# A change to a kernel

A Trainium2 kernel in Tile. Each change is traced through the code before it is run; then its result is given, and at the end why.

## The inputs

From the reference program:

~~~python
D_MODEL = 1024
BATCH = 1
SEQ = 256
DEPTH = 2
N_META = 16
A_HEAD_DIM = 64
A_W = D_MODEL // 2
A_HEADS = A_W // A_HEAD_DIM
IDX_HEADS = 8
IDX_DIM = 64
TOPK_MAX = 256
B_HEAD_DIM = 64
B_HALF = B_HEAD_DIM // 2
B_W = D_MODEL // 4
B_HEADS = B_W // B_HEAD_DIM
C_HEAD_DIM = 64
C_W = D_MODEL // 4
C_HEADS = C_W // C_HEAD_DIM
RET_CHUNK = 128
ROPE_BASE = 10000.0
REL_BUCKETS = 32
REL_MAX_DIST = 128
D_FF = 4 * D_MODEL
Q_BLOCK = 128
EPS = 1e-6
IN_SIZES = (A_W, A_W, A_W, IDX_HEADS * IDX_DIM, IDX_DIM, IDX_HEADS, B_W, B_W, B_W, C_W, C_W, C_W, C_W)
IN_COLS = sum(IN_SIZES)
kernel_name = 'hybrid_dsa_diff_retention_block'
_first_inputs = setup_inputs
_narrow_inputs = setup_inputs
_drawn_inputs = setup_inputs
def setup_inputs(seed: int = 0) -> dict:
    key = jax.random.key(seed)
    ks = jax.random.split(key, 16)
    def nrm(k, shape, scale):
        return jax.random.normal(k, shape, jnp.float32) * scale
    return {
        'x': nrm(ks[0], (BATCH, SEQ, D_MODEL), 1.0),
        'meta': nrm(ks[1], (N_META, D_MODEL), 1.0),
        'rel_bias': nrm(ks[2], (REL_BUCKETS, A_HEADS + B_HEADS), 0.5),
        'w_in': nrm(ks[3], (DEPTH, D_MODEL, IN_COLS), D_MODEL ** -0.5),
        'norm_mix': 1.0 + nrm(ks[4], (DEPTH, D_MODEL), 0.01),
        'diff_lambda': nrm(ks[5], (DEPTH, 4, B_HALF), 0.1),
        'diff_norm': 1.0 + nrm(ks[6], (DEPTH, B_HEAD_DIM), 0.01),
        'ret_norm': 1.0 + nrm(ks[7], (DEPTH, C_W), 0.01),
        'w_out': nrm(ks[8], (DEPTH, D_MODEL, D_MODEL), 0.5 * D_MODEL ** -0.5),
        'norm_ff': 1.0 + nrm(ks[9], (DEPTH, D_MODEL), 0.01),
        'w_ff1': nrm(ks[10], (DEPTH, D_MODEL, D_FF), D_MODEL ** -0.5),
        'w_ff2': nrm(ks[11], (DEPTH, D_FF, D_MODEL), 0.5 * D_FF ** -0.5),
        'final_norm': 1.0 + nrm(ks[12], (D_MODEL,), 0.01),
    }
def setup_inputs(seed=0):
    import zlib
    import numpy as np
    out = dict(_first_inputs(seed))
    spreads = {}
    factors = {'norm_mix': 4.444,
     'diff_norm': 8.0,
     'ret_norm': 8.0,
     'norm_ff': 6.019,
     'final_norm': 5.776}
    for name, (base, spread) in spreads.items():
        noise = np.random.default_rng([zlib.crc32(name.encode()), seed]).standard_normal(out[name].shape)
        drawn = base * np.exp(spread * noise) if base else spread * noise
        out[name] = jnp.asarray(drawn.astype(out[name].dtype))
    for name, factor in factors.items():
        out[name] = (out[name] * factor).astype(out[name].dtype)
    return out
def setup_inputs(seed=0):
    out = dict(_narrow_inputs(seed))
    wider = {'diff_norm': 11.67, 'ret_norm': 4.11, 'norm_ff': 3.48, 'final_norm': 6.5}
    for name, times in wider.items():
        mean = out[name].mean()
        out[name] = (mean + times * (out[name] - mean)).astype(out[name].dtype)
    return out
def setup_inputs(seed=0):
    import zlib
    import numpy as np
    out = dict(_drawn_inputs(seed))
    spreads = {}
    factors = {}
    for name, (base, spread) in spreads.items():
        noise = np.random.default_rng([zlib.crc32(name.encode()), seed]).standard_normal(out[name].shape)
        drawn = base * np.exp(spread * noise) if base else spread * noise
        out[name] = jnp.asarray(drawn.astype(out[name].dtype))
    for name, factor in factors.items():
        out[name] = (out[name] * factor).astype(out[name].dtype)
    return out
~~~

## The kernel

This version passes the check below. Parts that the changes do not touch are left out, as marked.

~~~python
import math
from contextlib import ExitStack
import concourse.bass as bass
import concourse.tile as tile
from concourse import mybir
from concourse._compat import with_exitstack
F = mybir.dt.float32
R = mybir.dt.float32r
AF = mybir.ActivationFunctionType
OP = mybir.AluOpType
AX = mybir.AxisListType
D = 1024
SEQ = 256
NM = 16
T = SEQ + NM
DEPTH = 2
EPS = 1e-6
FILL = 2.0 ** 126
MARK = -3.0e38
TOPK = min(256, SEQ // 4)
NBUCKET = 32
N_IN, N_OUT, N_F1, N_F2 = 31, 8, 32, 32
N_UNITS = N_IN + N_OUT + N_F1 + N_F2
C_ID, C_ONES, C_COS, C_SIN, C_NEG, C_DEC, C_DECM, C_EXP = 0, 128, 256, 528, 800, 1072, 2608, 2880
C_M2, C_M4, C_ALL = 2896, 2928, 2992
P_MIX, P_FF, P_DN, P_RN = 0, 16, 32, 34
P_ALL = 38
PHASES = ("evac", "none", "quarter", "half", "most", "all")
PLACES = {
    "i_head": (33, 34, 36, 40, 46, 45, 52, 46),
    "i_round": (55, 57, 62, 64, 74, 77, 86, 91),
    "i_mask": (94,),
    "b_pair": (70, 87),
    "b_norm": (78, 79, 95, 98),
    "b_keys": (80, 83, 96, 101),
    "b_keys2": (92, 95, 104, 110),
    "a_bias": (96, 98, 107, 113, 131, 132, 140, 145),
    "a_pair": (105, 116, 134, 148),
    "a_norm": (109, 110, 119, 127, 137, 144, 155, 156),
    "a_keys": (117, 122, 127, 138, 145, 154, 163, 168),
    "b_values": (86,),
    "b_meta": (115,),
    "e_wi2": (28,),
    "r_pv": (124, 167),
    "r_norm": (125, 171),
    "r_scale": (129, 179),
    "r_out": (142, 181),
    "rot_tables": (99,),
    "c_pair": (158, 163),
    "c_values": (139,),
    "c_meta": (162,),
    "a_meta": (169,),
    "b_first": (91,),
    "b_soft": (74, 84),
    "a_soft": (124, 136),
    "a_pv": (175, 181, 187, 195),
    "factor": (17, 18, 23),
    "block_factors": (27,),
}
AFTER = {
    "e_ki": 24,
    "e_wi": 14,
    "e_qi": 8,
    "e_mul": 6,
    "b_split": 6,
    "e_v": 6,
    "e_v2": 10,
    "a_v": 10,
    "e_rot": 9,
    "e_gate": 7,
    "e_gate2": 13,
    "e_relu": 10,
    "e_split": 10,
    "e_ff": 6,
    "f_norm": 10,
    "e_out": 7,
    "o_norm": 12,
    "square": 26,
}
LAST_FFN = [(1, j) for j in range(4)]
for _k in range(28):
    LAST_FFN += [(2, _k), (1, _k + 4)]
LAST_FFN += [(2, _k) for _k in range(28, 32)]
NRAW = 6
POOL_LO = (5, 6, 7, 8, 10, 11, 12, 13, 14, 15, 16, 17, 20, 24, 28, 34, 36)
LATE_LO = (1, 13, 15, 18, 30, 35, 36, 37, 38)
@with_exitstack
def block_kernel(ctx: ExitStack, tc: tile.TileContext, W, hin, cst, onehot, rbe, par, fin, dlam, out):
    nc = tc.nc
    ctx.enter_context(tc.manual_schedule())
    V, S, G, PE = nc.vector, nc.scalar, nc.gpsimd, nc.tensor
    const = ctx.enter_context(tc.tile_pool(name="const", bufs=1))
    wpool = ctx.enter_context(tc.tile_pool(name="wpool", bufs=4))
    ckp = ctx.enter_context(tc.tile_pool(name="ckp", bufs=16))
    work = ctx.enter_context(tc.tile_pool(name="work", bufs=1))
    small = ctx.enter_context(tc.tile_pool(name="small", bufs=3))
    dram = ctx.enter_context(tc.tile_pool(name="dram", bufs=1, space=bass.MemoryType.DRAM))
    pmm = ctx.enter_context(tc.tile_pool(name="pmm", bufs=4, space=bass.MemoryType.PSUM))
    pat = ctx.enter_context(tc.tile_pool(name="pat", bufs=4, space=bass.MemoryType.PSUM))
    def ck(shape, dt, name):
        return ckp.tile(shape, dt, name=name, tag="ck")
    def att():
        return pat.tile([128, 512], F, name="att", tag="att")
    def acc_bank():
        return pmm.tile([128, 512], F, name="mm", tag="mm")
    def wk(shape, name, dt=F):
        return work.tile(shape, dt, name=name)
    def ta(name, shape=(128, T)):
        return work.tile(list(shape), F, name=name, tag="ta", bufs=9)
    def tb(name, shape=(128, 416)):
        return work.tile(list(shape), F, name=name, tag="tb", bufs=7)
    events = {}
    def at(slot, phase, f, *a):
        events.setdefault((slot, phase), []).append((f, a))
    def fire(slot, phase):
        for f, a in events.pop((slot, phase), []):
            f(*a)
    def place(slot, p, f, *a):
        at(slot + p // 6, PHASES[p % 6], f, *a)
    raws, split = {}, {}
    def load(i, parts=1):
        if i >= DEPTH * N_UNITS or i in raws:
            return
        raw = wpool.tile([128, 8, 128], F, name="raw", bufs=NRAW)
        n = 8 // parts
        for a in range(parts):
            nc.sync.dma_start(raw[:, a * n:a * n + n], W[i // N_UNITS, i % N_UNITS][:, a * n:a * n + n])
        raws[i] = raw
    def to_hi(i, parts=1, eng=None):
        if i >= DEPTH * N_UNITS or ("hi", i) in split:
            return
        raw = raws[i]
        hi = wpool.tile([128, 8, 128], R, name="hi")
        n = 8 // parts
        for a in range(parts):
            p = slice(a * n, a * n + n)
            if eng is G:
                G.tensor_scalar(hi[:, p], raw[:, p], 1.0, 0.0, OP.mult, OP.add)
            else:
                S.activation(hi[:, p], raw[:, p], AF.Copy)
        split["hi", i] = hi
    def to_lo(i, parts=1, which=None):
        if which is None and (i >= DEPTH * N_UNITS or ("lo", i) in split):
            return
        raw, hi = raws[i], split["hi", i]
        lo = split["lo", i] if which == 1 else wpool.tile([128, 8, 128], R, name="lo")
        n = 8 // parts
        eng = G if i % N_UNITS in POOL_LO else V
        for a in range(parts) if which is None else (which,):
            p = slice(a * n, a * n + n)
            eng.tensor_tensor(lo[:, p], raw[:, p], hi[:, p].bitcast(F), OP.subtract)
        split["lo", i] = lo
    def mm(ps, wt, xs, ks, first=True, last=True):
        hi, lo = wt
        for j, k in enumerate(ks):
            xh, xl = xs(k)
            PE.matmul(ps, hi[:, k, :], xh, start=first and j == 0, stop=False)
            PE.matmul(ps, hi[:, k, :], xl, start=False, stop=False)
            PE.matmul(ps, lo[:, k, :], xh, start=False, stop=last and j == len(ks) - 1)
    def first_pair(cols, xs):
        ps = acc_bank(), acc_bank()
        wt = [(split.pop(("hi", i)), split.pop(("lo", i))) for i in range(2)]
        for k in range(8):
            for i in range(2):
                mm(ps[i][:, cols[i]], wt[i], xs, (k,), k == 0, k == 7)
            if k == 3:
                to_hi(3)
        for i in range(2):
            for p in PHASES:
                fire(i, p)
            to_hi(i + 3)
            to_lo(i + 2)
            load(i + NRAW + 2)
        return ps
    def slot(i, ps, cols, xs, first=True, last=True, ks=tuple(range(8)), then=None):
        fire(i, "evac")
        fire(i, "none")
        if ps is None:
            ps = acc_bank()
        wt = split.pop(("hi", i)), split.pop(("lo", i))
        mm(ps[:, cols], wt, xs, ks[:2], first, False)
        fire(i, "quarter")
        mm(ps[:, cols], wt, xs, ks[2:4], False, False)
        if then is None:
            if i % N_UNITS != N_IN + 1:
                to_hi(i + 3)
            if i % N_UNITS not in LATE_LO:
                to_lo(i + 2)
            load(i + NRAW + 2)
        fire(i, "half")
        if then is None:
            to_lo(i + 2)
        else:
            then()
        mm(ps[:, cols], wt, xs, ks[4:6], False, False)
        fire(i, "most")
        mm(ps[:, cols], wt, xs, ks[6:], False, last)
        fire(i, "all")
        return ps, wt
    h = const.tile([128, 8, T], F, name="h")
    uh = const.tile([128, 8, T], R, name="uh")
    ul = const.tile([128, 8, T], R, name="ul")
    pr = const.tile([128, P_ALL], F, name="pr")
    cs = const.tile([128, C_ALL], F, name="cs")
    for i in range(2):
        raws[i] = wpool.tile([128, 8, 128], F, name="raw", bufs=NRAW)
    for a in (0, 4):
        for i in range(2):
            nc.scalar.dma_start(raws[i][:, a:a + 4], W[0, i][:, a:a + 4])
    warm = const.tile([128, 1], F, name="warm")
    V.memset(warm, 0.0)
    S.activation(warm, warm, AF.Exp)
    z = const.tile([128, 128], F, name="z")
    G.memset(z, 0.0)
    idle = att()
    for _ in range(12):
        PE.matmul(idle[:, :128], z, z, start=True, stop=True)
    for a in range(0, 8, 2):
        nc.sync.dma_start(h[:, a:a + 2, :], hin[:, a:a + 2, :])
# ... lines 220 to 235 left out
    nb = const.tile([128, 12, T], F, name="nb")
    vbdT = const.tile([128, 8, 128], F, name="vbdT")
    kbdT = const.tile([128, 2, 32], F, name="kbdT")
    kmA = const.tile([128, 4, 32], F, name="kmA")
    kmB = const.tile([128, 2, 64], F, name="kmB")
    smT = const.tile([128, 2, T], F, name="smT")
    ss = const.tile([128, 12], F, name="ss")
    lam = const.tile([128, DEPTH], F, name="lam")
    dns = const.tile([128, DEPTH], F, name="dns")
    linit = [0.8 - 0.6 * math.exp(-0.3 * l) for l in range(DEPTH)]
    sacc = {}
    def norm_in(k, q0, gcol):
        g = pr[:, gcol + k:gcol + k + 1]
        S.activation(uh[:, k, q0:], h[:, k, q0:], AF.Copy, scale=g)
        V.scalar_tensor_tensor(ul[:, k, q0:], h[:, k, q0:], g, uh[:, k, q0:].bitcast(F), OP.mult, OP.subtract)
    def norm_sq(k, q0, eng, part=0):
        if k == 0:
            sacc.clear()
        sq = ta("sq") if part in sacc else tb("sacc", (128, T)) if part else wk([128, T], "sacc")
        S.activation(sq[:, q0:], h[:, k, q0:], AF.Square)
        if part in sacc:
            eng.tensor_tensor(sacc[part][:, q0:], sacc[part][:, q0:], sq[:, q0:], OP.add)
        else:
            sacc[part] = sq
    def token_factor(q0):
        starts = (16, 144, 0) if q0 == 0 else (16, 144)
        n = len(starts)
        ps = att()
        for b, t0 in enumerate(starts):
            for part in range(len(sacc)):
                PE.matmul(ps[:, b:b + 1], sacc[part][:, t0:t0 + 128], ones[:, 0:1],
                          start=part == 0, stop=part == len(sacc) - 1)
        v = small.tile([128, 3], F, name="nv")
        V.tensor_scalar(v[:, :n], ps[:, :n], 1.0 / D, EPS, OP.mult, OP.add)
        r = small.tile([128, 3], F, name="nr")
        G.tensor_tensor(r[:, :n], v[:, :n], nhalf[:, :n], OP.pow)
        return r
    bcast = {}
    def factor_to_rows(s, key, q0, squared):
        def one():
            bcast["r"] = token_factor(q0)
        def two():
            r, dg = bcast["r"], ta("dg")
            bcast["dg"] = dg
            for b in range(2):
                S.activation(dg[:, 16 + 128 * b:144 + 128 * b], ident, AF.Copy, scale=r[:, b:b + 1])
            if q0 == 0:
                S.activation(dg[:, 0:16], ident[:, 0:16], AF.Copy, scale=r[:, 2:3])
        def square():
            pb = att()
            PE.matmul(pb[:, q0:T], ones, sacc[0][:, q0:], start=True, stop=True)
            bc = work.tile([128, T], F, name="bc", bufs=2)
            V.tensor_scalar(bc[:, q0:], pb[:, q0:T], 1.0 / D, EPS, OP.mult, OP.add)
            V.reciprocal(bc[:, q0:], bc[:, q0:])
            bcast[key] = bc
        def three():
            pb = att()
            PE.matmul(pb[:, q0:T], ones, bcast["dg"][:, q0:T], start=True, stop=True)
            bc = work.tile([128, T], F, name="bc", bufs=2)
            S.activation(bc[:, q0:], pb[:, q0:T], AF.Copy)
            bcast[key] = bc
# ... lines 297 to 302 left out
    split["hi", 1] = wpool.tile([128, 8, 128], R, name="hi")
    for k in range(8):
        norm_in(k, 0, P_MIX)
        if k in (1, 5):
            p = slice(k - 1, k + 3)
            S.activation(split["hi", 1][:, p], raws[1][:, p], AF.Copy)
            for i in range(2):
# ... lines 310 to 316 left out
    def late_constants(a, z):
        nc.scalar.dma_start(cs[:, a:z], cst[:, a:z])
    at(14, "half", late_constants, C_COS, C_NEG)
    at(20, "half", late_constants, C_DEC, C_EXP)
    def clear():
        for z in (vbdT, smT[64:128]):
            G.memset(z, 0.0)
        G.memset(ss, 1.0)
    at(4, "none", clear)
    def bias_rows():
        oh = tb("oh", (NBUCKET + 1, 400))
        nc.scalar.dma_start(oh, onehot)
        rb = wk([NBUCKET + 1, 12], "rb")
        nc.scalar.dma_start(rb, rbe)
        dl = tb("dl", (128, DEPTH, 2, 2, 32))
        nc.scalar.dma_start(dl.rearrange("p a b c d -> p (a b c d)"),
                          bass.AP(tensor=dlam.tensor, offset=dlam.offset, ap=[[0, 128], [1, DEPTH * 128]]))
        bcast["oh"], bcast["rb"], bcast["dl"] = oh, rb, dl
    def bias_table():
        ps = att()
        PE.matmul(ps[:12, :400], bcast["rb"], bcast["oh"], start=True, stop=True)
        row = tb("row", (12, 400))
        V.tensor_copy(row, ps[:12, :400])
        bcast["row"] = row
    def bias_write():
        row = bcast["row"]
        scr = dram.tile([32, 12, 400], F, name="scr")
        nc.scalar.dma_start(scr.rearrange("p h c -> h p c"), row[:, None, :].to_broadcast([12, 32, 400]))
        bcast["scr"] = scr[:]
    def bias_read(a, h0, n):
        s = bcast["scr"]
        nc.scalar.dma_start(nb[32 * a:32 * a + 32, h0:h0 + n],
                            bass.AP(tensor=s.tensor, offset=s.offset + 127 - 32 * a + 400 * h0,
                                    ap=[[4799, 32], [400, n], [1, T]]))
    def lambdas():
        dl = bcast["dl"]
        pd = tb("pd", (128, DEPTH * 2, 32))
        V.tensor_tensor(pd, dl[:, :, :, 0, :].rearrange("p a b d -> p (a b) d"),
                        dl[:, :, :, 1, :].rearrange("p a b d -> p (a b) d"), OP.mult)
        sd = small.tile([128, DEPTH, 2], F, name="sd", bufs=1)
        V.tensor_reduce(sd.rearrange("p a b -> p (a b)"), pd, AX.X, OP.add)
        S.activation(sd, sd, AF.Exp)
        V.tensor_tensor(lam, sd[:, :, 0], sd[:, :, 1], OP.subtract)
        for l in range(DEPTH):
            V.tensor_scalar(lam[:, l:l + 1], lam[:, l:l + 1], linit[l], None, OP.add)
            V.tensor_scalar(dns[:, l:l + 1], pr[:, P_DN + l:P_DN + l + 1], 1.0 - linit[l], None, OP.mult)
    at(1, "none", bias_rows)
# ... lines 364 to 368 left out
    at(6, "half", lambdas)
    T0 = slice(0, 144)
    T1 = slice(144, 416)
    def meta_cols(x):
        return x[:, 0:288].rearrange("p (t c) -> p t c", t=2)[:, :, 0:16]
    def mixer(l):
# ... lines 375 to 377 left out
        st = {}
        key = ("bc", l)
        factor_to_rows(b, key, 0, False)
        def block_factors():
            for n, mask in ((2, mask2), (4, mask4)):
                f = small.tile([128, n, 16], F, name="bf%d" % n, bufs=1)
                V.tensor_tensor(f, mask, bcast[key][:, None, 0:16].to_broadcast([128, n, 16]), OP.mult)
                st["bf", n] = f
        def blocks_of(dst, ps, n):
            V.tensor_tensor(dst.rearrange("p (a c) -> p a c", a=n), ps[:, None, 0:16].to_broadcast([128, n, 16]),
                            st["bf", n], OP.mult)
        def e_ki(ps):
            bc = bcast[key]
            f = att()[:, :T]
            k2 = ck([128, 2, T], R, "ki")
            kh, kl = k2[:, 0], k2[:, 1]
            V.tensor_tensor(f[64:128], ps[64:128, :T], bc[64:128], OP.mult)
            V.tensor_tensor(kh[64:128], ps[64:128, :T], bc[64:128], OP.mult)
            S.activation(kh[0:64], f[64:128], AF.Copy)
            for r in (slice(64, 128), slice(0, 64)):
                V.tensor_tensor(kl[r], f[64:128], kh[64:128].bitcast(F), OP.subtract)
            st["ki"] = kh, kl
        def e_wi(ps):
            wiT = wk([8, T], "wiT")
            S.activation(wiT, ps[0:8, :T], AF.Copy, scale=8.0 ** -0.5 * 64.0 ** -0.5)
            st["wiT"] = wiT
        def e_wi2():
            pw = att()
            for t in range(2):
                PE.transpose(pw[:, t * 8:t * 8 + 8], st["wiT"][:, 16 + 128 * t:144 + 128 * t], ident[:8, :8])
            wi = small.tile([128, 2, 8], F, name="wi", bufs=1)
            V.tensor_copy(wi, pw[:, :16].rearrange("p (t h) -> p t h", t=2))
            st["wi"] = wi
        def e_qi(ps, m):
            if m % 2 == 0:
                st["qi", m // 2] = ck([128, 4, T], R, "qi")
            for a in range(2):
                x = st["qi", m // 2][:, 2 * (m % 2) + a]
                r, o = slice(64 * a, 64 * a + 64), slice(64 - 64 * a, 128 - 64 * a)
                S.activation(x[r, NM:], ps[r, NM:T], AF.Copy)
                V.tensor_tensor(x[o, NM:], ps[r, NM:T], x[r, NM:].bitcast(F), OP.subtract)
        def e_mul(ps, name, m, n, n0, scale=None):
            bc = bcast[key]
            if name not in st:
                st[name] = ck([128, n, T], F, name)
            o = st[name][:, m, n0:]
            if scale is None:
                V.tensor_tensor(o, ps[:, n0:T], bc[:, n0:], OP.mult)
                if first:
                    blocks_of(kmA[:, m], ps, 2)
            else:
                V.scalar_tensor_tensor(o, ps[:, n0:T], scale, bc[:, n0:], OP.mult, OP.mult)
        def b_split(ps, name, m, n0, scale):
            if name not in st:
                st[name] = ck([128, 2, T], F, name)
            V.scalar_tensor_tensor(st[name][:, m, n0:], ps[:, n0:T], scale, bcast[key][:, n0:], OP.mult, OP.mult)
            if first and name == "kb":
                blocks_of(kmB[:, m], ps, 4)
        def e_v(ps, name, c0, vs):
            vt = ta("vt")
            S.activation(vt, ps[:, :T], AF.Copy)
            c = 32 * (vs if vs < 4 else vs % 2)
            blocks_of(vbdT[:, vs, c:c + 32], ps, 2)
            st["vt", vs] = vt
        def e_v2(name, c0, vs):
            vt = st.pop(("vt", vs))
            if name not in st:
                st[name] = ck([128, 2, 512], F, name)
            pt = att()
            for t in range(2):
                PE.transpose(pt[:, t * 128:t * 128 + 128], vt[:, 16 + 128 * t:144 + 128 * t], ident)
            for t in range(2):
                S.activation(st[name][:, t, c0:c0 + 128], pt[:, t * 128:t * 128 + 128], AF.Copy,
                             scale=bcast["r"][:, t:t + 1])
        def rot_tables():
            st["cosr"] = wk([128, T], "cosr")
            st["sinr"] = wk([128, T], "sinr")
            V.tensor_tensor(st["cosr"], cos, bcast[key], OP.mult)
            V.tensor_tensor(st["sinr"], sin, bcast[key], OP.mult)
        def e_rot(ps, name, m, n0):
            if name not in st:
                st[name] = ck([128, 2, T], F, name)
            x, y = ta("ra"), ta("ry")
            V.tensor_tensor(x[:, n0:], ps[:, n0:T], st["cosr"][:, n0:], OP.mult)
            for q in range(4):
                i, o = 32 * q, 32 * (q ^ 1)
                V.tensor_tensor(y[o:o + 32, n0:], ps[i:i + 32, n0:T], st["sinr"][i:i + 32, n0:], OP.mult)
            G.tensor_tensor(st[name][:, m, n0:], x[:, n0:], y[:, n0:], OP.add)
            if name == "kr":
                G.tensor_tensor(kbdT[:, m].rearrange("p (a c) -> p a c", a=2),
                                st[name][:, m, None, 0:16].to_broadcast([128, 2, 16]), mask2, OP.mult)
        def e_gate(ps, m):
            if m == 0:
                st["sil"] = ck([128, 2, T], F, "sil")
            x, e = ta("gx"), ta("ge")
            V.tensor_tensor(x[:, q0:], ps[:, q0:T], bcast[key][:, q0:], OP.mult)
            S.activation(e[:, q0:], x[:, q0:], AF.Exp, scale=-1.0)
            st["g", m] = (x, e)
        def e_gate2(m):
            x, e = st.pop(("g", m))
            V.tensor_scalar(e[:, q0:], e[:, q0:], 1.0, None, OP.add)
            V.reciprocal(e[:, q0:], e[:, q0:])
            V.tensor_tensor(st["sil"][:, m, q0:], x[:, q0:], e[:, q0:], OP.mult)
        def i_head(hd):
            if hd == 0:
                st["acc"] = wk([128, 416], "acc")
            acc = st["acc"]
            ps = att()
            q = st["qi", hd // 4][:, hd % 4]
            for sl, c, n in ((T0, 16, 144), (T1, 144, 272)):
                for i, k in enumerate(st["ki"]):
                    PE.matmul(ps[:, sl], q[:, c:c + 128], k[:, :n], start=i == 0, stop=i == 1)
            rl = ps[:, :416]
            S.activation(rl, rl, AF.Relu)
            for t, sl in enumerate((T0, T1)):
                base = acc[:, sl] if hd else (cneg[:, 128:272] if t == 0 else cneg)
                V.scalar_tensor_tensor(acc[:, sl], rl[:, sl], st["wi"][:, t, hd:hd + 1], base, OP.mult, OP.add)
        def i_round(_):
            acc = st["acc"]
            m8 = [small.tile([128, 8], F, name="m8") for _ in range(2)]
            for m, sl in zip(m8, (T0, T1)):
                V.max(m, acc[:, sl])
            for m, sl in zip(m8, (T0, T1)):
                V.match_replace(acc[:, sl], m, acc[:, sl], MARK)
        def i_mask():
            st["mask"] = wk([128, 416], "mask")
            V.tensor_scalar(st["mask"], st["acc"], -2.0e38, FILL, OP.is_ge, OP.mult)
        def softmax_parts(ps, t, bias0, bias1, mn, sm, e=None):
            V.tensor_tensor_reduce(t[:, T0], ps[:, T0], bias0, 1.0, 3.0e38, OP.add, OP.min, mn[:, 0:1])
            V.tensor_tensor_reduce(t[:, T1], ps[:, T1], bias1, 1.0, 3.0e38, OP.add, OP.min, mn[:, 1:2])
            e = t if e is None else e
            S.activation(e[:, T0], t[:, T0], AF.Exp, bias=mn[:, 0:1], scale=-1.0, accum_out=sm[:, 0:1])
            S.activation(e[:, T1], t[:, T1], AF.Exp, bias=mn[:, 1:2], scale=-1.0, accum_out=sm[:, 1:2])
        def to_keys(p, dst):
            pt = att()
            for a, c in enumerate((16, 160, 288)):
                PE.transpose(pt[:, a * 128:a * 128 + 128], p[:, c:c + 128], ident)
            S.activation(dst, pt[:, :384], AF.Copy)
        def meta_softmax(name, plan, q, km, bias):
            tiles = km.shape[1]
            per = 8 // tiles
            x = {}
            def two():
                ps = att()
                for i in range(tiles):
                    PE.matmul(ps[:16, i * per * 16:(i + 1) * per * 16], st[q][:, i, 0:16], km[:, i, :],
                              start=True, stop=True)
                t = ta("mt", (16, 8, 16))
                if bias.ndim == 4:
                    V.tensor_tensor(t.rearrange("p (h a) c -> p h a c", a=2),
                                    ps[:16, :128].rearrange("p (h a c) -> p h a c", a=2, c=16), bias, OP.add)
                else:
                    V.tensor_tensor(t, ps[:16, :128].rearrange("p (h c) -> p h c", c=16), bias, OP.add)
                mn = small.tile([16, 8], F, name="mmn", bufs=1)
                V.tensor_reduce(mn, t, AX.X, OP.min)
                G.tensor_tensor(t, t, mn[:, :, None].to_broadcast([16, 8, 16]), OP.subtract)
                S.activation(t, t, AF.Exp, scale=-1.0)
                x["t"] = t
            def three():
                t = x["t"]
                sm = small.tile([16, 8], F, name="msm", bufs=1)
                V.tensor_reduce(sm, t, AX.X, OP.add)
                V.reciprocal(sm, sm)
                G.tensor_tensor(t, t, sm[:, :, None].to_broadcast([16, 8, 16]), OP.mult)
                st[name] = t
            for p, f in zip(PLACES[plan], (two, three)):
                place(b, p, f)
        def meta_v(name, vs, n):
            vb = att()
            for i in range(n):
                PE.transpose(vb[:, 128 * i:128 * i + 128], vbdT[:, vs + i, :], ident)
            st[name] = ta("vm", (128, n, 128))
            S.activation(st[name], vb[:, :n * 128].rearrange("p (i c) -> p i c", i=n), AF.Copy)
        def a_bias(hd):
            t = tb("ap")
            G.tensor_tensor(t[:, T0], st["mask"][:, T0], nb[:, hd, 128:272], OP.add)
            G.tensor_tensor(t[:, T1], st["mask"][:, T1], nb[:, hd, :], OP.add)
            st["a", hd] = t
        def a_pair(m):
            banks = [att() for _ in range(2)]
            for sl, c, n in ((T0, 16, 144), (T1, 144, 272)):
                for a, ps in enumerate(banks):
                    r = slice(64 * a, 64 * a + 64)
                    PE.matmul(ps[:, sl], st["qa"][r, m, c:c + 128], st["ka"][r, m, 0:n], start=True, stop=True)
            for a, ps in enumerate(banks):
                hd = 2 * m + a
                t = st["a", hd]
                mn = small.tile([128, 2], F, name="mn")
                sm = small.tile([128, 2], F, name="sm")
                softmax_parts(ps, t, t[:, T0], t[:, T1], mn, sm)
                st["as", hd] = sm
        def a_norm(hd):
            t, sm = st["a", hd], st.pop(("as", hd))
            V.reciprocal(sm, sm)
            for a, sl in enumerate((T0, T1)):
                S.activation(t[:, sl], t[:, sl], AF.Copy, scale=sm[:, a:a + 1])
        def a_keys(hd):
            if hd == 0:
                st["pm"] = wk([128, 2, 8, 16], "pm")
                st["pT"] = []
            if hd % 2 == 0:
                st["pT"].append(ck([128, 2, 384], F, "pT"))
            t = st.pop(("a", hd))
            S.activation(st["pm"][:, :, hd, :], meta_cols(t), AF.Copy)
            to_keys(t, st["pT"][hd // 2][:, hd % 2, :])
        def a_meta():
            pt = att()
            for t in range(2):
                PE.transpose(pt[:, 16 + 128 * t:144 + 128 * t],
                             st["pm"][:, t].rearrange("p h c -> p (h c)"), ident)
            if first:
                PE.transpose(pt[:, 0:16], st["ameta"].rearrange("p h c -> p (h c)"), ident[:16, :16])
            st["pmT"] = wk([128, T], "pmT")
            S.activation(st["pmT"][:, q0:], pt[:, q0:T], AF.Copy)
            st["oh"][0] = ck([128, 4, T], R, "oh0")
            st["ol"][0] = ck([128, 4, T], R, "ol0")
        def a_v(i):
            meta_v(("va", i), i, 1)
        def a_pv(i):
            ps = att()
            vb = st.pop(("va", i))[:, 0, :]
            PE.matmul(ps[:, q0:T], vb, st["pmT"][:, q0:], start=True, stop=False)
            for a in range(2):
                o = slice(64 * a, 64 * a + 64)
                f = slice(128 * i + 64 * a, 128 * i + 64 * a + 64)
                pT = st["pT"][i][:, a, :]
                PE.matmul(ps[o, 144:T], st["va"][:, 1, f], pT[:, 256:384], start=False, stop=False)
                PE.matmul(ps[o, 16:T], st["va"][:, 0, f], pT[:, 0:256], start=False, stop=True)
            oh, ol = st["oh"][0][:, i, q0:], st["ol"][0][:, i, q0:]
            S.activation(oh, ps[:, q0:T], AF.Copy)
            V.tensor_tensor(ol, ps[:, q0:T], oh.bitcast(F), OP.subtract)
        def b_pair(m):
            if m == 0:
                st["oh"] = [None, ck([128, 4, T], R, "oh1")]
                st["ol"] = [None, ck([128, 4, T], R, "ol1")]
            banks = [att(), acc_bank(), att(), acc_bank()]
            for sl, c, n in ((T0, 16, 144), (T1, 144, 272)):
                for g, ps in enumerate(banks):
                    r = slice(32 * g, 32 * g + 32)
                    PE.matmul(ps[:, sl], st["qb"][r, m, c:c + 128], st["kb"][r, m, 0:n], start=True, stop=True)
            for a in range(2):
                hd = 2 * m + a
                mn = small.tile([128, 4], F, name="bmn")
                sm = small.tile([128, 4], F, name="bsm")
                p = [tb("bp") for _ in range(2)]
                for c in range(2):
                    softmax_parts(banks[2 * a + c], p[c], nb[:, 8 + hd, 128:272], nb[:, 8 + hd, :],
                                  mn[:, 2 * c:2 * c + 2], sm[:, 2 * c:2 * c + 2], None if c else banks[2 * a])
                st["b", hd] = (p, sm, banks[2 * a])
        def b_norm(hd):
            p, sm, _ = st["b", hd]
            V.reciprocal(sm, sm)
            V.tensor_scalar(sm[:, 2:4], sm[:, 2:4], lam[:, l:l + 1], None, OP.mult)
            for t, sl in enumerate((T0, T1)):
                G.tensor_scalar(p[1][:, sl], p[1][:, sl], sm[:, 2 + t:3 + t], 0.0, OP.mult, OP.add)
        def b_keys(hd):
            (w, p1), sm, e = st.pop(("b", hd))
            for t, sl in enumerate((T0, T1)):
                V.scalar_tensor_tensor(w[:, sl], e[:, sl], sm[:, t:t + 1], p1[:, sl], OP.mult, OP.subtract)
            if hd == 0:
                st["wm"] = wk([128, 2, 4, 16], "wm")
                st["wT"] = []
            if hd % 2 == 0:
                st["wT"].append(ck([128, 2, 384], F, "wT"))
            S.activation(st["wm"][:, :, hd, :], meta_cols(w), AF.Copy)
            st["w", hd] = w
        def b_keys2(hd):
            to_keys(st.pop(("w", hd)), st["wT"][hd // 2][:, hd % 2, :])
        def b_first():
            p4 = st["bmeta"].rearrange("p (h a) c -> p h a c", a=2)
            w = ta("mw", (16, 4, 16))
            V.tensor_scalar(w, p4[:, :, 1, :], lam[:16, l:l + 1], None, OP.mult)
            V.tensor_tensor(w, p4[:, :, 0, :], w, OP.subtract)
            st["bmeta"] = w
        def b_values():
            meta_v("vb", 4, 2)
        def b_meta():
            pt = att()
            for t in range(2):
                PE.transpose(pt[:64, 16 + 128 * t:144 + 128 * t],
                             st["wm"][:, t].rearrange("p h c -> p (h c)"), ident)
            if first:
                PE.transpose(pt[:64, 0:16], st["bmeta"].rearrange("p h c -> p (h c)"), ident[:16, :16])
            S.activation(smT[0:64, 0, q0:], pt[:64, q0:T], AF.Copy)
        def c_pair(m):
            banks = [att() for _ in range(2)]
            for o, k0, c0, n in ((0, 16, 16, 256), (256, 144, 144, 128)):
                for a, ps in enumerate(banks):
                    r = slice(64 * a, 64 * a + 64)
                    PE.matmul(ps[:, o:o + n], st["kr"][r, m, k0:k0 + 128], st["qr"][r, m, c0:c0 + n],
                              start=True, stop=True)
            sT = ck([128, 2, 384], F, "sT")
            st.setdefault("sT", []).append(sT)
            for a, ps in enumerate(banks):
                V.tensor_tensor(sT[:, a, :], ps[:, :384], dec[:, 2 * m + a, :], OP.mult)
        def c_values():
            meta_v("vc", 6, 2)
        def c_meta():
            ps = att()
            for i in range(2):
                PE.matmul(ps[32 * i:32 * i + 32, q0:T], kbdT[:, i, :], st["qr"][:, i, q0:],
                          start=True, stop=True)
            V.tensor_tensor(smT[0:64, 1, q0:], ps[0:64, q0:T], decm[0:64, q0:], OP.mult)
        def r_pv(w):
            o = acc_bank()
            om = att() if first else None
            vball = st[("vb", "vc")[w]]
            x4 = st[("wT", "sT")[w]]
            for i in range(2):
                vb = vball[:, i, :]
                for t in range(2):
                    c0 = t * 256 + i * 128
                    PE.matmul(o[:, c0:c0 + 128], smT[:, w, 16 + 128 * t:144 + 128 * t], vb, start=True, stop=False)
                    for a in range(2):
                        hd = 2 * i + a
                        f = slice(256 * w + 64 * hd, 256 * w + 64 * hd + 64)
                        c = slice(c0 + 64 * a, c0 + 64 * a + 64)
                        x = x4[i][:, a, :]
                        PE.matmul(o[:, c], x[:, 128 * t:128 * t + 128], st["vbc"][:, 0, f],
                                  start=False, stop=t == 0 and a == 1)
                        if t:
                            PE.matmul(o[:, c], x[:, 256:384], st["vbc"][:, 1, f], start=False, stop=a == 1)
                if first:
                    PE.matmul(om[:16, i * 128:i * 128 + 128], smT[:, w, 0:16], vb, start=True, stop=True)
            st["o", w] = (o, om)
        def r_norm(w):
# ... lines 704 to 706 left out
            S.activation(sq, o, AF.Square)
            V.tensor_reduce(ss[:, 0:8], sq.rearrange("p (g d) -> p g d", d=64), AX.X, OP.add)
            if first:
                sqm = ta("hsqm", (16, 256))
                S.activation(sqm, om[:16, :256], AF.Square)
                V.tensor_reduce(ss[:16, 8:12], sqm.rearrange("p (g d) -> p g d", d=64), AX.X, OP.add)
            v = small.tile([128, 12], F, name="hv", bufs=1)
            V.tensor_scalar(v[:, :n], ss[:, :n], 1.0 / 64, EPS, OP.mult, OP.add)
            G.tensor_tensor(v[:, :n], v[:, :n], nhalf[:, :n], OP.pow)
            st["r", w] = v
# ... lines 717 to 729 left out
        def r_out(w):
            on, onm = st.pop(("on", w))
            for i in range(2):
                pt = att()
                for t in range(2):
                    PE.transpose(pt[:, 16 + 128 * t:144 + 128 * t],
# ... lines 736 to 752 left out
        units += [("kb", m) for m in range(2)] + [("qb", m) for m in range(2)] + [("vb", m) for m in range(2)]
        units += [("ka", m) for m in range(4)] + [("qa", m) for m in range(4)]
        units += [("vc", m) for m in range(2)] + [("kr", m) for m in range(2)] + [("qr", m) for m in range(2)]
        units += [("gc", m) for m in range(2)] + [("va", m) for m in range(4)]
        full = ("ki", "vb", "kb", "ka", "vc", "kr", "va")
        for f in (block_factors, e_wi2, i_mask, b_values, b_meta, rot_tables, c_values, c_meta, a_meta):
            place(b, PLACES[f.__name__][0], f)
        for f in (i_head, i_round, b_pair, b_norm, b_keys, b_keys2, a_bias, a_pair, a_norm, a_keys,
                  r_pv, r_norm, r_scale, r_out, c_pair):
            for a, p in enumerate(PLACES[f.__name__]):
                place(b, p, f, a)
        if first:
            meta_softmax("bmeta", "b_soft", "qb", kmB,
                         nb[0:16, 8:12, None, 144:160].to_broadcast([16, 4, 2, 16]))
            place(b, PLACES["b_first"][0], b_first)
            meta_softmax("ameta", "a_soft", "qa", kmA, nb[0:16, 0:8, 144:160])
        def after(i, f, *a):
            place(i, AFTER[f.__name__], f, *a)
        for u, (kind, *m) in enumerate(units):
            m = m[0] if m else 0
            i = b + u
            n0 = 0 if kind in full else NM if kind == "qi" else q0
            if first and u < 2:
                if u == 0:
                    pair = first_pair((slice(0, T), slice(0, T)), lambda k: (uh[:, k], ul[:, k]))
                ps = pair[u]
            else:
                ps, _ = slot(i, None, slice(n0, T), lambda k: (uh[:, k, n0:T], ul[:, k, n0:T]))
            if kind == "ki":
                after(i, e_ki, ps)
                after(i, e_wi, ps)
            elif kind == "qi":
                after(i, e_qi, ps, m)
            elif kind == "ka":
                after(i, e_mul, ps, kind, m, 4, 0)
            elif kind == "qa":
                after(i, e_mul, ps, kind, m, 4, q0, -(64.0 ** -0.5))
            elif kind in ("kb", "qb"):
# ... lines 791 to 802 left out
            else:
                after(i, e_gate, ps, m)
                after(i, e_gate2, m)
        def xs(k):
            return st["oh"][k // 4][:, k % 4, q0:], st["ol"][k // 4][:, k % 4, q0:]
        def e_out(ps, m):
            V.tensor_tensor(h[:, m, q0:], h[:, m, q0:], ps[:, q0:T], OP.add)
        def o_norm(m):
            norm_in(m, q0, P_FF + 8 * l)
            norm_sq(m, q0, G)
        late = []
        def finish():
            for ps, wt, m in late:
                mm(ps[:, q0:T], wt, xs, (3,), False, True)
            to_hi(b + N_IN + 4)
            to_lo(b + N_IN + 4)
            to_hi(b + N_IN + 5)
            load(b + N_IN + NRAW + 4)
        for m in range(8):
            i = b + N_IN + m
            ks = (0, 1, 2, 4, 5, 6, 7) if m < 2 else (0, 1, 2, 4, 5, 6, 7, 3)
            ps, wt = slot(i, None, slice(q0, T), xs, True, m >= 2, ks, finish if m == 2 else None)
            if m < 2:
                late.append((ps, wt, m))
                at(b + N_IN + 3, "evac", e_out, ps, m)
                at(b + N_IN + 3, "half", o_norm, m)
# ... lines 829 to 831 left out
    def ffn_rows():
# ... lines 833 to 835 left out
        def factors():
            ps = att()
            for t in range(2):
                PE.matmul(ps[:, t:t + 1], sacc[0][:, 16 + 128 * t:144 + 128 * t], ones[:, 0:1],
                          start=t == 0, stop=t == 1)
            r2 = small.tile([128, 2], F, name="r2", bufs=1)
            V.tensor_scalar(r2, ps[:, :2], 1.0 / D, EPS, OP.mult, OP.add)
            V.reciprocal(r2, r2)
            scale["r2"] = r2
        def rows(t, a):
            if a == 0:
                hT.append(ck([128, 1024], F, "hT"))
            pt = att()
            for m in range(4):
                PE.transpose(pt[:, 128 * m:128 * m + 128], h[:, 4 * a + m, 16 + 128 * t:144 + 128 * t], ident)
            S.activation(hT[t][:, 512 * a:512 * a + 512], pt, AF.Copy)
        def gains():
            g = ck([128, 1024], F, "fg")
            nc.sync.dma_start(g, bass.AP(tensor=fin.tensor, offset=fin.offset, ap=[[0, 128], [1, D]]))
            scale["g"] = g
        def e_relu(ps, n):
            r = ta("fr")
            S.activation(r[:, q0:], ps[:, q0:T], AF.Relu)
            V.tensor_tensor(r[:, q0:], r[:, q0:], r[:, q0:], OP.mult)
            rs[n] = r
        def e_split(n):
            if n % 4 == 0:
                sx[n // 4] = ck([128, 4, T], R, "sh"), ck([128, 4, T], R, "sl")
            r = rs.pop(n)
            hi, lo = (x[:, n % 4, q0:] for x in sx[n // 4])
            S.activation(hi, r[:, q0:], AF.Copy)
            V.tensor_tensor(lo, r[:, q0:], hi.bitcast(F), OP.subtract)
        def pairs(wt, k, t, which, cols=(slice(0, 512), slice(512, 1024))):
            xh, xl = (x[:, k % 4, 16 + 128 * t:144 + 128 * t] for x in sx[k // 4])
            w = [x.rearrange("p a c -> p (a c)") for x in wt]
            for x, part in {"hi": ((xh, 0), (xl, 0)), "lo": ((xh, 1),)}[which]:
                for c in cols:
                    a, b = divmod(c.start, 512)
                    PE.matmul(acc[t, a][:, b:b + c.stop - c.start], x, w[part][:, c],
                              start=k == 0 and x is xh and part == 0, stop=k == 31 and part == 1 and c.stop % 512 == 0)
        def second(i, k):
            fire(i, "evac")
            fire(i, "none")
            if k == 0:
                for t in range(2):
                    for a in range(2):
                        acc[t, a] = att()
            hi, lo = split.pop(("hi", i)), split.pop(("lo", i))
            pairs((hi, lo), k, 0, "hi")
# ... lines 885 to 894 left out
        ms = small.tile([128, 6], F, name="ms", bufs=1)
        def last(t):
            y = ck([128, 1024], F, "y")
            half = [slice(0, 512), slice(512, 1024)]
            for a, c in enumerate([slice(0, 512), slice(512, 768), slice(768, 1024)] if t else half):
                b, n = c.start % 512, c.stop - c.start
                V.scalar_tensor_tensor(y[:, c], acc[t, c.start // 512][:, b:b + n], scale["r2"][:, t:t + 1],
                                       hT[t][:, c], OP.mult, OP.add)
                S.activation(tb("junk", (128, 512))[:, :n], y[:, c], AF.Square, scale=float(D) ** -0.5,
                             accum_out=ms[:, 2 * t + a:2 * t + a + 1])
# ... lines 905 to 908 left out
            v = small.tile([128, 1], F, name="nv")
            if t:
                V.scalar_tensor_tensor(ms[:, 2:3], ms[:, 2:3], EPS, ms[:, 3:4], OP.add, OP.add)
                V.tensor_tensor(v, ms[:, 2:3], ms[:, 4:5], OP.add)
            else:
                V.scalar_tensor_tensor(v, ms[:, 0:1], EPS, ms[:, 1:2], OP.add, OP.add)
            r = small.tile([128, 1], F, name="nr")
            G.tensor_tensor(r, v, nhalf[:, :1], OP.pow)
            for a in range(2):
                c, d = slice(256 * a, 256 * a + 256), slice(512 + 256 * a, 768 + 256 * a)
                S.activation(o[:, c], yg[:, c], AF.Copy, scale=r)
                V.scalar_tensor_tensor(o[:, d], y[:, d], r, g[:, d], OP.mult, OP.mult)
# ... lines 921 to 926 left out
        for n, (kind, j) in enumerate(LAST_FFN[:-4]):
            i = b + n
            if kind == 1:
                ps, _ = slot(i, None, slice(q0, T), lambda k: (uh[:, k, q0:], ul[:, k, q0:]))
                place(i, AFTER["e_relu"], e_relu, ps, j)
                place(i, AFTER["e_split"], e_split, j)
            else:
                second(i, j)
        n0 = len(LAST_FFN) - 4
        wt = {}
        for n in range(4):
            i = b + n0 + n
            fire(i, "evac")
            fire(i, "none")
            if n == 0:
                to_hi(i + 3)
            wt[n] = split["hi", i], split["lo", i]
            pairs(wt[n], 28 + n, 0, "hi")
            fire(i, "quarter")
            fire(i, "half")
            if n < 2:
                to_lo(i + 2)
            pairs(wt[n], 28 + n, 0, "lo")
            fire(i, "most")
            fire(i, "all")
        fire(b + n0 + 4, "evac")
        for n in range(4):
            if n == 1:
                last(0)
            if n < 2:
                pairs(wt[n], 28 + n, 1, "hi")
                pairs(wt[n], 28 + n, 1, "lo")
        for c in (slice(0, 512), slice(512, 768), slice(768, 1024)):
            for n in (2, 3):
                pairs(wt[n], 28 + n, 1, "hi", [c])
                pairs(wt[n], 28 + n, 1, "lo", [c])
        last(1)
    def ffn(l):
        q0 = 0 if l == 0 else NM
        b = l * N_UNITS + N_IN + N_OUT
        key = ("r2", l)
        factor_to_rows(b, key, q0, True)
        sh, sl, rs = [], [], {}
        def e_relu(ps, n):
            r = ta("fr")
            S.activation(r[:, q0:], ps[:, q0:T], AF.Relu)
            V.tensor_tensor(r[:, q0:], r[:, q0:], r[:, q0:], OP.mult)
            rs[n] = r
        def e_split(n):
            if n % 4 == 0:
                sh.append(ck([128, 4, T], R, "sh"))
                sl.append(ck([128, 4, T], R, "sl"))
            r = rs.pop(n)
            hi, lo = sh[n // 4][:, n % 4, q0:], sl[n // 4][:, n % 4, q0:]
            S.activation(hi, r[:, q0:], AF.Copy)
            V.tensor_tensor(lo, r[:, q0:], hi.bitcast(F), OP.subtract)
        def e_ff(ps, m):
            t = ta("ft")
            V.tensor_tensor(t[:, q0:], ps[:, q0:T], bcast[key][:, q0:], OP.mult)
            V.tensor_tensor(h[:, m, q0:], h[:, m, q0:], t[:, q0:], OP.add)
        def f_norm(m):
            norm_in(m, q0, P_MIX + 8 * (l + 1))
            norm_sq(m, q0, G)
        ps = None
        for j in range(64):
            i = b + j
            if j < 32:
                ps, _ = slot(i, None, slice(q0, T), lambda k: (uh[:, k, q0:], ul[:, k, q0:]))
            else:
                m, kq = divmod(j - 32, 4)
                def xs(k):
                    a = 2 * kq + k // 4
                    return sh[a][:, k % 4, q0:], sl[a][:, k % 4, q0:]
                ps, _ = slot(i, ps if kq else None, slice(q0, T), xs, kq == 0, kq == 3)
            if j < 32:
                place(i, AFTER["e_relu"], e_relu, ps, j)
# ... lines 1003 to 1009 left out
    ffn_rows()
    assert not events, events
def _constants(np):
    c = np.zeros((128, C_ALL), np.float32)
# ... lines 1014 to 1018 left out
    c[:, C_COS:C_COS + T] = np.tile(cos, (4, 1))
# ... lines 1020 to 1024 left out
    for hd in range(4):
        def g(d):
            return np.where(d >= 0, np.exp(lg[hd] * np.maximum(d, 0)) * 0.125, 0.0)
# ... lines 1028 to 1046 left out
def _columns(np):
    sizes = (512, 512, 512, 512, 64, 8, 256, 256, 256, 256, 256, 256, 256)
    off = np.concatenate([[0], np.cumsum(sizes)])
    qa, ka, va, qi, ki, wi, qb, kb, vb, qc, kc, vc, gc = [np.arange(off[i], off[i + 1]) for i in range(13)]
    pad = np.full(56, -1)
    return np.concatenate([wi, pad, ki, qi, kb, qb, vb, ka, qa, vc, kc, qc, gc, va])
def _layout(np, inputs):
    a = {k: np.asarray(v) for k, v in inputs.items()}
    cols = _columns(np)
    def blocks(w):
        k, m = w.shape[0] // 1024, w.shape[1] // 128
        return w.reshape(k, 8, 128, m, 128).transpose(3, 0, 2, 1, 4).reshape(m * k, 128, 8, 128)
# ... lines 1059 to 1067 left out
    W = np.ascontiguousarray(np.stack(units))
    hcat = np.concatenate([a["meta"], a["x"][0]], 0)
    hin = np.ascontiguousarray(hcat.T.reshape(8, 128, T).transpose(1, 0, 2))
    def col(v):
        return v.reshape(-1, 128).T
    par = np.ascontiguousarray(np.concatenate(
        [col(a["norm_mix"].reshape(-1)), col(a["norm_ff"].reshape(-1))]
        + [np.tile(a["diff_norm"][l], 2)[:, None] for l in range(DEPTH)]
# ... lines 1076 to 1081 left out
def kernel(**inputs):
# ... lines 1083 to 1087 left out
    args = [nc.dram_tensor(n, v.shape, mybir.dt.from_np(v.dtype), kind="ExternalInput").ap()
            for n, v in arrays.items()]
    o = nc.dram_tensor("out_0_dram", (SEQ, D), F, kind="ExternalOutput").ap()
# ... lines 1091 to 1095 left out
~~~

## The check

Each version is built for the chip and then run in the instruction-level simulator with its race detector on. The run must end, and the outputs must be finite and agree with the reference within bounds. A version can fail by a data race, a semaphore race, a deadlock, NaN or inf, wrong values, a read of memory that it has not written, or a refusal by the build. The simulator fills memory that was never written with NaN and refuses most reads of bytes that still belong to an earlier tile. Tile gives a tile its slot at its first write; tiles of one tag take their slots in the order in which the code first writes them, while other ready work may be reordered; a deadlock over slots is found when the kernel is built. The race detector takes semaphore waits and drains, with what follows from them, as order. Queue order serves between TensorE's matmuls and transposes, except in the row-tile case below; on another engine it does not order a compute instruction's write after an earlier compute instruction's read, whatever the distance. It also counts as data races, when nothing orders them, two engines on one PSUM bank and 32-partition quadrant, reads included; two matmuls from different row tiles of one tiling mode into one bank and quadrant; and two Pool instructions in which different Q7 cores both read or both write the same 16 partitions, the cores being counted from each operand's start partition. A wait on an engine's compute instruction covers its earlier compute instructions. Most reads of SBUF or PSUM bytes last written under another tensor's name are refused, padding included.

## Change 1, to the kernel above

~~~diff
--- before.py
+++ after.py
@@ -35,9 +35,9 @@
     "b_keys": (80, 83, 96, 101),
     "b_keys2": (92, 95, 104, 110),
     "a_bias": (96, 98, 107, 113, 131, 132, 140, 145),
-    "a_pair": (105, 116, 134, 148),
-    "a_norm": (109, 110, 119, 127, 137, 144, 155, 156),
-    "a_keys": (117, 122, 127, 138, 145, 154, 163, 168),
+    "a_pair": (115, 147),
+    "a_norm": (119, 120, 122, 126, 151, 152, 154, 156),
+    "a_keys": (124, 126, 128, 138, 157, 159, 163, 168),
     "b_values": (86,),
     "b_meta": (115,),
     "e_wi2": (28,),
@@ -554,13 +554,13 @@
             G.tensor_tensor(t[:, T1], st["mask"][:, T1], nb[:, hd, :], OP.add)
             st["a", hd] = t
         def a_pair(m):
-            banks = [att() for _ in range(2)]
+            banks = [att(), acc_bank(), att(), acc_bank()]
             for sl, c, n in ((T0, 16, 144), (T1, 144, 272)):
                 for a, ps in enumerate(banks):
-                    r = slice(64 * a, 64 * a + 64)
-                    PE.matmul(ps[:, sl], st["qa"][r, m, c:c + 128], st["ka"][r, m, 0:n], start=True, stop=True)
+                    r, j = slice(64 * (a % 2), 64 * (a % 2) + 64), 2 * m + a // 2
+                    PE.matmul(ps[:, sl], st["qa"][r, j, c:c + 128], st["ka"][r, j, 0:n], start=True, stop=True)
             for a, ps in enumerate(banks):
-                hd = 2 * m + a
+                hd = 4 * m + a
                 t = st["a", hd]
                 mn = small.tile([128, 2], F, name="mn")
                 sm = small.tile([128, 2], F, name="sm")
~~~

### Trace

1. The diff, hunk by hunk.
- `PLACES`: `a_pair` shrinks from four places to (115, 147). `a_norm` and `a_keys` get new places. `a_bias` is unchanged.
- `a_pair` banks: two `att()` tiles become `att(), acc_bank(), att(), acc_bank()`, so tags "att" and "mm" take two banks each.
- `a_pair` matmul: `r` alternates between rows 0-63 and 64-127, and the block index is `j = 2*m + a//2` in `qa` and `ka`.
- `a_pair` loop: `hd = 4*m + a`, so each call handles four heads. Each head takes a `small` tile named "mn" and one named "sm".

2. Trip counts. `for a, p in enumerate(PLACES[f.__name__])` now calls a_pair(0) and a_pair(1).
- m=0 gives j = 0,0,1,1 and hd = 0..3.
- m=1 gives j = 2,2,3,3 and hd = 4..7.
- The old code had block m with heads 2m and 2m+1, so j = hd//2 and the row half hd%2 agree with it. Every head is covered once, and the values are as before.

3. Are the operands there in time? From the sizes and `units`, u0 is ki, u1-4 qi, u5-6 kb, u7-8 qb, u9-10 vb, u11-14 ka, u15-18 qa, and u19-20 vc.
- Place 115 is slot b+19, phase 1 ("none"). Blocks qa 0 and 1 come from units 15 and 16, and `e_mul` runs 6 places later, so unit 16 is evacuated at slot 17 "evac". ka 0 and 1 are earlier.
- Place 147 is slot 24 "half". qa 3 is evacuated at slot 19 "evac".
- Both calls find their operands written.

4. Bias tiles. a_bias(0..3) run at 96, 98, 107 and 113, before 115. a_bias(4..7) run at 131, 132, 140 and 145, before 147. `st["a", hd]` exists for all four heads in each call.

5. Does tag "tb" with 7 slots hold?
- At 96, b_keys(2) is waiting in the same place, and b_keys2(3) at 110 ends the last `w`. By 115 the live tiles are heads 0..3, which is four.
- Releases follow a_keys at 124, 126, 128 and 138.
- At 131 and 132 only head 3 of heads 0..3 is left, so with heads 4 and 5 three `a_bias` tiles are live. At 145 heads 4..7 are live, again four.
- The "tb" tag is not exhausted.

6. PSUM banks. Each pool has four bufs.
- In a_pair the four tiles are separate banks, so the two row halves (row tiles at 0 and 64) never share a bank within the call. This keeps clear of the TensorE row-tile collision that the Trainium skill describes under "PSUM — Partial Sum Buffer".
- At 115 the event fires in `slot` before `ps = acc_bank()`. The earlier slot's bank no longer waits for its evacuation: unit 18 is evacuated at slot 19 "evac", just before. The "mm" tag then carries the two score banks, and the coming slot bank fits.
- At 147 the slot bank of unit 24 is open, unit 23's bank waits for `e_rot` at +9 (slot 24 "half", by arithmetic the same place), and two score banks are added. That is at most four.
- The score banks are read only inside a_pair, by `V.tensor_tensor_reduce`, so their readers are already written when the next bank is asked for.

7. "mn" tiles: `small` has bufs=3, and four are taken per call. Does the fourth wait on a later line? `mn` is written by the reduce and last read by `S.activation(... bias=mn[:, 1:2] ...)` within the same `softmax_parts`. The fourth `mn` (hd 3) reuses head 0's slot once head 0's second Exp is done. That Exp is issued before head 3 begins, so "mn" closes.

8. "sm" tiles: the same pool and the same bufs=3, with `sm = small.tile([128, 2], F, name="sm")`. No `bufs=` override is given, and `bsm` and `msm` are other names. The lifetime differs: `st["as", hd] = sm` keeps the tile until a_norm(hd). There `V.reciprocal(sm, sm)` and two `S.activation(t[:, sl], ..., scale=sm[:, a:a + 1])` read it.

9. By hand, a_pair(0) at 115:
- hd 0 first writes its sm by `accum_out=sm[:, 0:1]` and takes slot 0.
- hd 1 takes slot 1.
- hd 2 takes slot 2.
- hd 3's first Exp has an accum_out into a fourth sm. All three slots are held, and the oldest is released only after a_norm(0).
- a_norm(0) is at place 119, slot b+19 phase 5 ("all"), which is traced after the whole of a_pair(0).

10. Can a_norm(0) overtake? It needs V.reciprocal on sm 0, then two activations on ScalarE. The hd 3 Exp is on ScalarE too and is written earlier. Under `tc.manual_schedule()` the written order is taken to be the engine order, and ScalarE is strict FIFO by the Trainium skill's "PSUM — Partial Sum Buffer". The Exp of head 3 then waits for a release that depends on activations behind it on the same queue. That is a cycle. Only a scheduler free to pull a_norm(0) forward would avoid it, and the kernel opens in manual mode.

11. Compare the earlier placement to see whether the limit was respected. The old a_pair(0) at 105 held sm 0 and 1. a_norm ran at 109 and 110, and the next pair was at 116. The pair at 134 came after the norm at 127, and the pair at 148 after the norm at 144. No more than two were ever held. In the new order a_pair(1) at 147 repeats the fault with heads 4..7, their norms being at 151 to 156.

12. Remaining places.
- a_norm precedes a_keys for every head: 119/124, 120/126, 122/128, 126/138, 151/157, 152/159, 154/163, 156/168.
- pT tiles are appended at even heads in order. pT 3 is full at 168, a_meta follows at 169, and a_pv starts at 175.
- `ck` allocation order moves only slightly. Its full lifetime table cannot be formed, since some `ck` users are in left-out lines (r_out).

13. Weighing. Indices, banks, operands and tb slots hold. The "sm" tag needs four live tiles against three slots, with the releasing reader behind the blocked writer on ScalarE. This happens in the first layer whatever the data, and the build should find the slot cycle before any simulation. The forecast is a deadlock. The small remaining doubt is how strictly manual scheduling keeps the written order.

Verdict before the run: it deadlocks (chance of passing: 5 in 100).

### Result

The version deadlocked.

~~~text
DeadlockException: Deadlock detected!
Tile sm_1223 (needed by I-1226, InstActivation from kernel.py::509) is waiting for a slot of tag 'sm' (without tag= or offset=, a tile's tag is its name) of pool 'small' (bufs=3); all of that tag's slots are held by sm_1205, sm_1211, sm_1217.
Tile raw_1288 (needed by I-1289, InstDMACopy from kernel.py::127) is waiting for a slot of tag 'raw' (without tag= or offset=, a tile's tag is its name) of pool 'wpool' (bufs=6); all of that tag's slots are held by raw_1025, raw_1085, raw_1129, raw_1167, raw_1245, raw_943.
If the tiles on a line above must be live at the same time, raise bufs= for their tag or give some of them another tag.
  line 1091, in kernel: with tile.TileContext(nc) as tc:
~~~

## Trying a fix

Steps 8 to 10 found this: sm_1223 is head 3's statistic in a_pair(0), and sm_1205, sm_1211 and sm_1217 are those of heads 0 to 2, held for a_norm. The raw_1288 line is a likely consequence. A fourth "sm" slot keeps the four-head grouping.

~~~diff
--- before.py
+++ after.py
@@ -564,5 +564,5 @@
                 t = st["a", hd]
                 mn = small.tile([128, 2], F, name="mn")
-                sm = small.tile([128, 2], F, name="sm")
+                sm = small.tile([128, 2], F, name="sm", bufs=4)
                 softmax_parts(ps, t, t[:, T0], t[:, T1], mn, sm)
                 st["as", hd] = sm
~~~

Four slots hold heads 0 to 3 until their norms at 119 to 126; heads 4 to 7 come at 147, after all four are released. The cost is one small SBUF slot. A hidden risk is "mm" at 147: the banks of units 23 and 24 plus two score banks make exactly four, because e_rot of unit 23 is registered after a_pair. No older bank should remain, so a pass is likely. Chance of passing: 88 in 100.

The patched version passed the check.

The run confirms that a fourth "sm" slot removes the deadlock, with the `raw` wait gone too, and that the banks suffice; the patched version was not run on a chip. The patch cures the fault, keeps the whole change and costs one small SBUF slot. The forecast's "No older bank should remain", with its `e_rot` for unit 23, rests partly on left-out lines. No other printed place needs the same mending.

## Why change 1 failed

The rule, from the message and the code: a tag needs a slot for the new tile beside those still live when its next first write comes, if the instructions that would free one of those are written behind that write on the same engine under `tc.manual_schedule()` or otherwise cannot run before it. Before the change each `a_pair` call filled two slots, and both norms came before the next call, so three were enough.

On a chip. The build stops while the instructions are being ordered, so no program exists and nothing reaches a chip.

The trace in hindsight. The forecast was right, and step 9 decided it, on the lifetime set out in step 8.

Step 10 took the written order under `tc.manual_schedule()` as the engine order, a guess about the builder; the deadlock agrees with it, since the build did not pull `a_norm(0)` forward. The failing build did not show the repeat at 147 named in step 11; the patched version keeps that call and has room for it. Its pass also agrees with the bank counts of step 6. Step 12 left the `ck` table open because of left-out lines; no run names a `ck` tile. The trace did not foresee the `raw` line.

To carry over. When a change makes one call handle more heads or tiles, count for each tag the tiles that outlive the loop body against `bufs=`, and see whether all the instructions that would free one of them are written after the first write that needs a slot and cannot run before it. A tile used up within one trip, like `mn` here, can share three slots where four kept at once for a later event, like `sm`, cannot.
